# A change to a kernel

A Trainium2 kernel in raw Bass. Each change is traced through the code before it is run; then its result is given, and at the end why.

## The inputs

From the reference program:

~~~python
D_MODEL = 1024
BATCH = 1
SEQ = 256
DEPTH = 2
DEC_BATCH = 8
DEC_SEQ = 8
PAST_LEN = 2048
PAGE_SIZE = 128
D_MIX = D_MODEL
D_SSD = D_MIX // 2
SSD_HEAD_DIM = 64
N_SSD_HEADS = D_SSD // SSD_HEAD_DIM
N_SSD_GROUPS = 2
SSD_HEADS_PER_GROUP = N_SSD_HEADS // N_SSD_GROUPS
D_STATE = 128
CONV_W = 4
CONV_DIM = D_SSD + 2 * N_SSD_GROUPS * D_STATE
D_ATTN = D_MIX - D_SSD
HEAD_DIM = 64
N_Q_HEADS = D_ATTN // HEAD_DIM
N_KV_HEADS = 2
Q_PER_KV = N_Q_HEADS // N_KV_HEADS
KV_DIM = N_KV_HEADS * HEAD_DIM
WINDOW = 128
BLOCK = 128
ROPE_THETA = 10000.0
N_META = 16
META_PAD = (-N_META) % BLOCK
IN_DIM = D_SSD + CONV_DIM + N_SSD_HEADS + D_ATTN + 2 * KV_DIM
D_FF = 2816
N_EXPERTS = 8
TOP_K = 2
MOE_BLOCK = 128
N_DENSE = (DEPTH + 1) // 2
N_MOE = DEPTH // 2
EPS = 1e-6
NEG = -1e30
ATTN_SCALE = HEAD_DIM ** -0.5
kernel_name = 'hymba_ssd_swa_sink_moe_step'
~~~

The reference program's inputs, by name, type and shape:

~~~text
x_prompt: float32 [1, 256, 1024]
x_sample: float32 [8, 8, 1024]
state_ssm: float32 [2, 8, 8, 64, 128]
state_conv: float32 [2, 8, 3, 1024]
cache_meta_k: float32 [2, 8, 16, 2, 64]
cache_meta_v: float32 [2, 8, 16, 2, 64]
cache_win_k: float32 [2, 8, 128, 2, 64]
cache_win_v: float32 [2, 8, 128, 2, 64]
meta_tokens: float32 [16, 1024]
norm_mix_w: float32 [2, 1024]
w_in: float32 [2, 1024, 2312]
conv_w: float32 [2, 4, 1024]
conv_b: float32 [2, 1024]
dt_bias: float32 [2, 8]
a_log: float32 [2, 8]
d_skip: float32 [2, 8]
ssd_norm_w: float32 [2, 512]
q_norm_w: float32 [2, 64]
k_norm_w: float32 [2, 64]
sinks: float32 [2, 8]
attn_norm_w: float32 [2, 512]
w_out: float32 [2, 1024, 1024]
norm_ffn_w: float32 [2, 1024]
w_gate: float32 [1, 1024, 2816]
w_up: float32 [1, 1024, 2816]
w_down: float32 [1, 2816, 1024]
w_router: float32 [1, 1024, 8]
moe_w_gate: float32 [1, 8, 1024, 2816]
moe_w_up: float32 [1, 8, 1024, 2816]
moe_w_down: float32 [1, 8, 2816, 1024]
~~~

## The kernel

This version passes the check below. Parts that the changes do not touch are left out, as marked.

~~~python
from contextlib import ExitStack
import numpy as np
import concourse.bass as bass
from concourse import mybir
F32 = mybir.dt.float32
U32 = mybir.dt.uint32
I32 = mybir.dt.int32
ALU = mybir.AluOpType
ACT = mybir.ActivationFunctionType
AX = mybir.AxisListType
D = 1024
DK = D // 128
# ... lines 13 to 16 left out
NT = NP + SB * ST
TILES = ((0, 128), (128, 128), (256, NT - 256))
# ... lines 19 to 56 left out
R_MIX, R_FFN, R_CW, R_CB, R_SSD, R_ATT = 0, 8, 16, 48, 56, 60
def constants():
# ... lines 59 to 65 left out
    parts = {"ident": np.eye(128, dtype=np.float32)}
    parts["upper"] = np.concatenate([rows(upper[a:a + n, UPPER[i][0]:]) for i, (a, n) in enumerate(TILES)], 1)
    parts["lower"] = np.concatenate([rows(lower[a:a + n, :LOWER[i]]) for i, (a, n) in enumerate(TILES)], 1)
    parts["halves"] = np.kron(np.eye(2), np.ones((64, 64))).astype(np.float32)
# ... lines 70 to 90 left out
    last = np.concatenate([(j <= i) & (i - j < WIN), np.ones((128, META), bool)], 1)
# ... lines 92 to 96 left out
    parts["batch"] = rows(np.concatenate([np.zeros((NP - 256, SB)), np.kron(np.eye(SB), np.ones((ST, 1)))]).astype(np.float32))
# ... lines 98 to 124 left out
def weight_loads(a, l):
# ... lines 126 to 144 left out
    if l == 0:
# ... lines 146 to 149 left out
        for i in range(DOWN_SLABS):
            loads = []
            for half in range(2):
                mine = [(j, f) for j, (h, f) in enumerate(blocks[4 * i:4 * i + 4]) if h == half]
# ... lines 154 to 160 left out
def hymba_step(nc, a, o):
# ... lines 162 to 164 left out
    for n, loads in enumerate(fixed):
# ... lines 166 to 171 left out
    with scope:
# ... lines 173 to 176 left out
        bank = [scope.enter_context(nc.psum_tensor(f"bank{i}", [128, 512], F32)) for i in range(8)]
# ... lines 178 to 184 left out
        arena = sb("arena", arena_cols)
# ... lines 186 to 189 left out
        xg_rows = nc.dram_tensor("xg_rows", [(PASSES * EXPERTS + 1) * SLOTS, D], F32, kind="Internal").ap()
        y_rows = nc.dram_tensor("y_rows", [(PASSES * EXPERTS + 1) * SLOTS, D], F32, kind="Internal").ap()
# ... lines 192 to 198 left out
        ident, halves, turn, cosT, sinT, iota = (C(x) for x in ("ident", "halves", "turn", "cos", "sin", "iota"))
# ... lines 200 to 205 left out
        def take(n):
            at[0] += n
            assert at[0] <= arena_cols, at[0]
            return arena[:, at[0] - n:at[0]]
# ... lines 210 to 229 left out
        tmp2 = [arena[:, at[0] - 2048 + 1008 * i:at[0] - 2048 + 1008 * (i + 1)].rearrange("p (j t) -> p j t", j=3)
# ... lines 231 to 262 left out
        h0_third = arena[:, at[0]:at[0] + 1024]
# ... lines 264 to 269 left out
        rstd = take(NT)
        rstd_m = take(NT)
        wdt = take(64).rearrange("p (k n) -> p k n", k=DK)
        xtok_in = arena[:, 9 * NT:9 * NT + 3 * D]
        xtok_in = xtok_in.rearrange("p (i n) -> p i n", i=3)
        squares = [arena[:, at9:at9 + DK * NT].rearrange("p (k t) -> p k t", k=DK) for at9 in (9 * NT + DK * RAWC + DK * NPAD, 9 * NT + DK * RAWC)]
        squares = [squares[0], squares[1], squares[0], squares[0]]
        hidT = arena[:, 0:FC * NT].rearrange("p (f t) -> p f t", f=FC)
        HALF = NT // 2
        up_s = arena[:, 7392:7392 + 2 * NT].rearrange("p (c t) -> p c t", c=2)
        gate_s = arena[:, 16888:16888 + 2 * NT].rearrange("p (c t) -> p c t", c=2)
        wsum = [[arena[:, a0 + 512 * i:a0 + 512 * i + 512].rearrange("p (k n) -> p k n", k=4) for i in range(3)] for a0 in (8896, 11464)]
        tsum = [arena[:, a0:a0 + 4 * HALF].rearrange("p (k t) -> p k t", k=4) for a0 in (13000, 15040, 15712)]
        p1, u2, u3, u4 = (arena[:, a0:a0 + HALF] for a0 in (13672, 16384, 16552, 16720))
        PRODUCTS = ((1, 2, 3), (4, 0, 5))
        rstd_f = rstd_m
        hn_tok = arena[:, 0:3072].rearrange("p (i n) -> p i n", i=3)
        x_tok = arena[:, 3072:6144].rearrange("p (i n) -> p i n", i=3)
        hid_ = arena[:, 6144:6144 + FC * SLOTS]
        xg_ = arena[:, 8944:8944 + DK * SLOTS]
        ytok = arena[0:SLOTS, 9840:9840 + D]
        yT = arena[:, 10864:10864 + DK * SLOTS]
        pick = arena[:, 10864:10864 + 3 * SLOTS].rearrange("p (i s) -> p i s", i=3)
        last_pick = arena[:, 11300:11300 + 3 * SLOTS].rearrange("p (i s) -> p i s", i=3)
        last_rows = arena[0:SLOTS, 8608:8608 + NT]
        xrows = arena[0:SLOTS, 13300:13300 + D]
        blank = arena[0:SLOTS, 10440:10440 + D]
        ysum = arena[:, 14400:14400 + 6 * D].rearrange("p (i c n) -> p i c n", i=3, c=2)
        gsil = [arena[:, 11760 + GROUP * SLOTS * i:11760 + GROUP * SLOTS * (i + 1)] for i in range(2)]
        route = arena[:, 12700:13100]
        w_row = arena[:, 14400:14400 + D]
        ranks = arena[:, 13120:13248]
        logitsT = arena[:, 13300:13300 + NT]
        rstd_t = arena[:, 13110:13113]
        def R(i, n=24, w=8):
            return route[:, i:i + n].rearrange("p (i e) -> p i e", e=w)
        sm = [0]
        def little(n):
            sm[0] += n
# ... lines 309 to 314 stand in the diff
        sink_s = [little(2) for _ in range(LAYERS)]
        dtb = [little(8) for _ in range(LAYERS)]
        alog = [little(8) for _ in range(LAYERS)]
        nega = little(8)
        dt = little(24).rearrange("p (i h) -> p i h", i=3)
        dta = little(24).rearrange("p (i h) -> p i h", i=3)
        dw = [little(24) for _ in range(5)]
        cstok = little(24).rearrange("p (i h) -> p i h", i=3)
        wdec = little(24).rearrange("p (i h) -> p i h", i=3)
        sink_c = [little(2) for _ in range(LAYERS)]
        nsink = [little(18) for _ in range(LAYERS)]
        nsink_s = [little(2) for _ in range(LAYERS)]
        nm, es, sums = little(18), little(18), little(18)
        nm_s, es_s, sums_s = little(2), little(2), little(2)
        rstd_y = little(2)
        csrow = rstd[0:8, :]
        ones = sb("ones", 128)
        slab_here = [sem(f"slab_here{i}") for i in range(RING)]
        slab_free = sem("slab_free")
        ident_here, const_here, tokens_here, params_here, small_here, sinks_here = (
            sem(x) for x in ("ident_here", "const_here", "tokens_here", "params_here", "small_here", "sinks_here"))
        conv_rows_here, caches_here, router_here = sem("conv_rows_here"), [sem(f"caches_here{i}") for i in range(2)], sem("router_here")
        h0_here = [sem(f"h0_here{i}") for i in range(4)]
        states_stored, kv_stored, outputs_stored = [sem(f"states_stored{i}") for i in range(2)], sem("kv_stored"), sem("outputs_stored")
        set_up, params_psum = sem("set_up"), sem("params_psum")
        xin_psum, xT_ready = sem("xin_psum"), sem("xT_ready")
        squares_ready, squares_added, sum_psum, rstd_ready, hn_ready = (sem(x) for x in ("squares_ready", "squares_added", "sum_psum", "rstd_ready", "hn_ready"))
        prev_psum, prev_ready = sem("prev_psum"), sem("prev_ready")
        proj_psum, proj_dve, proj_raw, proj_z = sem("proj_psum"), sem("proj_dve"), sem("proj_raw"), sem("proj_z")
        qksq_ready, qksum_psum, qkrstd_ready, qkn_ready, rot_psum, qk_ready = (
# ... lines 345 to 375 left out
        dve_step, act_step = sem("dve_step"), sem("act_step")
# ... lines 377 to 385 left out
        def _(sp):
            xp, xs, mt = a["x_prompt"][0], a["x_sample"].rearrange("b t d -> (b t) d"), a["meta_tokens"]
            sp.dma_start(xtok_in[0:META, 0, :], mt).then_inc(tokens_here, 16)
            sp.dma_start(xtok_in[META:128, 0, :], xp[0:112, :]).then_inc(tokens_here, 16)
            sp.dma_start(xtok_in[:, 1, :], xp[112:240, :]).then_inc(tokens_here, 16)
            sp.dma_start(xtok_in[0:16, 2, :], xp[240:256, :]).then_inc(tokens_here, 16)
            sp.dma_start(xtok_in[16:80, 2, :], xs).then_inc(tokens_here, 16)
            for n, loads in enumerate(fixed):
# ... lines 394 to 428 left out
                    e = sp.value_load(crowded[0:1, 1 + RANK_AT[k]:2 + RANK_AT[k]], min_val=0, max_val=EXPERTS - 1)
                else:
                    e = 0
                expert_slabs(k, e, RANK_AT[k + 1] if k < EXPERTS - 1 else None)
            fullest = sp.value_load(crowded[0:1, 0:1], min_val=0, max_val=8 * NT)
            yp, ys = o["y_prompt"][0], o["y_sample"].rearrange("b t d -> (b t) d")
            def outputs(done):
                sp.wait_ge(summed, done + 1)
                sp.dma_start(yp[0:112, :], x_tok[META:128, 0, :]).then_inc(tokens_stored, 16)
                sp.wait_ge(summed, done + 2)
                sp.dma_start(yp[112:240, :], x_tok[:, 1, :]).then_inc(tokens_stored, 16)
                sp.wait_ge(summed, done + 3)
                sp.dma_start(yp[240:256, :], x_tok[0:16, 2, :]).then_inc(tokens_stored, 16)
                sp.dma_start(ys, x_tok[16:80, 2, :]).then_inc(tokens_stored, 16)
            outputs(0)
            sp.wait_ge(tokens_stored, 16 * 4)
            with sp.If(fullest > 0):
                expert_rows(EXPERTS - 1, EXPERTS)
                with sp.Fori(1, PASSES) as b:
                    with sp.Fori(0, EXPERTS) as e:
                        expert_slabs(b * EXPERTS + e, e, b * EXPERTS + e + 1)
                outputs(3)
                sp.wait_ge(tokens_stored, 16 * 8)
        @block.gpsimd
        def _(pool):
            pool.memset(ones[:, :], 1.0).then_inc(set_up, 1)
            pool.memset(small[:, :], 0.0).then_inc(set_up, 1)
            pool.wait_ge(set_up, 2)
            pool.memset(eps, EPS).then_inc(set_up, 1)
            with nc.allow_non_contiguous_dma(reason="small tables"):
# ... lines 459 to 465 stand in the diff
                def sample_caches(l, half):
                    bs = slice(4 * half, 4 * half + 4)
                    pool.dma_start(winK[half], a["cache_win_k"][l, bs].rearrange("b w g d -> w b (g d)")).then_inc(caches_here[half], 16)
                    pool.dma_start(winV[half], a["cache_win_v"][l, bs].rearrange("b w g d -> w b (g d)")).then_inc(caches_here[half], 16)
                def meta_caches(l):
                    pool.dma_start(metK[:, :], a["cache_meta_k"][l].rearrange("b w g d -> (b w) (g d)")).then_inc(caches_here[0], 16)
                    pool.dma_start(metV[:, :, :], a["cache_meta_v"][l].rearrange("(h b) w g d -> (b w) h (g d)", h=2)).then_inc(caches_here[0], 16)
                def load_conv_rows(l):
                    pool.dma_start(conv_rows[0:24, :], a["state_conv"][l].rearrange("b r n -> (b r) n")).then_inc(conv_rows_here, 16)
                def load_tables(l):
                    for g in range(2):
                        half = slice(64 * g, 64 * g + 64)
                        pool.dma_start(qkw[2 * l][half, :], a["k_norm_w"][l].rearrange("(d o) -> d o", o=1)).then_inc(small_here, 16)
                        pool.dma_start(qkw[2 * l + 1][half, :], a["q_norm_w"][l].rearrange("(d o) -> d o", o=1)).then_inc(small_here, 16)
                        pool.dma_start(dskip[l][half, :], a["d_skip"][l][g:8:2].partition_broadcast(64)).then_inc(small_here, 16)
                    pool.dma_start(sinks[l], a["sinks"][l].partition_broadcast(128)).then_inc(small_here, 16)
                    pool.dma_start(dtb[l], a["dt_bias"][l].partition_broadcast(128)).then_inc(small_here, 16)
                    pool.dma_start(alog[l], a["a_log"][l].partition_broadcast(128)).then_inc(small_here, 16)
                load_conv_rows(0)
                pool.wait_ge(set_up, 3)
                pool.wait_ge(xin_psum, 4)
                load_tables(0)
                pool.wait_ge(proj_psum, 1)
                for l in range(LAYERS):
                    if l:
                        pool.wait_ge(hid_ready, 1)
                        load_conv_rows(l)
                        pool.wait_ge(small_here, 16 * 9 * l)
                        load_tables(l)
                        pool.memset(blank[:, :], 0.0).then_inc(set_up, 1)
                        pool.wait_ge(set_up, 4)
# ... lines 497 to 560 left out
                for i, (t0, n) in enumerate(TILES):
# ... lines 562 to 571 left out
                def rows_back(rows, paced=False):
                    for i, (t0, n) in enumerate(TILES):
# ... lines 574 to 584 left out
                with pool.If(fullest > 0):
                    with pool.Fori(1, PASSES) as b:
                        with pool.Fori(0, EXPERTS) as e:
                            expert_rows(b * EXPERTS + e, b * EXPERTS + e, b * EXPERTS + e - 1)
                    pool.wait_ge(placed, 5)
                    rows_back(more_of)
                    for i in range(3):
                        pool.wait_ge(y_here[i], 64)
            pool.wait_ge(outputs_stored, 16 * LAYERS * (2 + 2 * (3 + SB)))
            pool.wait_ge(kv_stored, 32 * LAYERS)
            for i in range(2):
                pool.wait_ge(states_stored[i], 64 * LAYERS)
        @block.tensor
        def _(pe):
            mm = nc.tensor.matmul
            owed = [0]
            def pay(ins):
                if owed[0]:
                    ins.then_inc(slab_free, 1)
                    owed[0] -= 1
                return ins
            def half_rows(i, half):
                t0, n = TILES[i]
                where = bank[((2, 5, 4), (6, 1, 2))[half][i]]
                for k in range(4 * half, 4 * half + 4):
                    ins = nc.tensor.transpose(where[0:n, 128 * (k % 4):128 * (k % 4) + 128], xT[:, k, t0:t0 + n], ident)
                ins.then_inc(xtok_psum, 1)
            def norm_sums(n):
                first = FOLDED[n]
# ... lines 614 to 620 stand in the diff
                i.then_inc(sum_psum, 1)
            pe.wait_ge(ident_here, 16)
            pe.wait_ge(set_up, 3)
            pe.wait_ge(tokens_here, 80)
            for k in range(DK):
                if k >= 4:
                    pe.wait_ge(xT_ready, k - 3)
                for i, (t0, n) in enumerate(TILES):
                    ins = nc.tensor.transpose(bank[1 + k % 4][:, t0:t0 + n], xtok_in[0:n, i, 128 * k:128 * k + 128], ident[0:n, 0:n])
                ins.then_inc(xin_psum, 1)
            pe.wait_ge(params_here, 16 * 7 * LAYERS)
# ... lines 632 to 643 stand in the diff
                        ins = mm(out, w[:, k, c0:c0 + 128], hnT[:, k, :], start=(k == 0), stop=(k == DK - 1))
                        if k < DK - 1:
                            pay(ins)
                    return ins
                def sl(n):
                    return slab(s0 + n).rearrange("p (k n) -> p k n", k=DK)
                wait_slab(pe, s0)
                vdt = slab(s0)[:, 0:DK * 136].rearrange("p (k n) -> p k n", k=DK)
                for i, (t0, n) in enumerate(TILES):
                    for k in range(DK):
                        if i == 0:
                            pe.wait_ge(hn_ready, 8 * 2 * l + k + 1)
                        ins = mm(bank[1][0:n, 136 * i:136 * i + 136], hnT[:, k, t0:t0 + n], vdt[:, k, :], start=(k == 0), stop=(k == DK - 1))
                ins.then_inc(proj_psum, 1)
                owed[0] += 1
                wait_slab(pe, s0 + 1)
                column_chunk(bank[2][:, 0:NT], slab(s0 + 1)[:, 0:DK * 128].rearrange("p (k n) -> p k n", k=DK), 0).then_inc(proj_psum, 1)
                owed[0] += 1
                for c in range(4):
                    if c >= 2:
                        pe.wait_ge(proj_dve, 7 * l + (2 if c == 2 else 3))
                    for k in range(DK):
                        if c == 0 and k % 4 == 0:
                            wait_slab(pe, s0 + 2 + k // 4)
                        w = slab(s0 + 2 + k // 4).rearrange("p (k n) -> p k n", k=4)[:, k % 4, :]
                        for g in range(2):
                            ins = mm(bank[1 + (2 + c) % 4][64 * g:64 * g + 64, 0:NT], w[:, 256 * g + 64 * c:256 * g + 64 * c + 64], hnT[:, k, :], start=(k == 0), stop=(k == DK - 1))
                        if k < DK - 1:
                            pay(ins)
                    ins.then_inc(proj_psum, 1)
# ... lines 674 to 702 left out
                def running_sums():
                    pe.wait_ge(dt_dve, 3 * (l + 1))
                    for i, (t0, n) in enumerate(TILES):
                        mm(bank[6][0:8, UPPER[i][0]:NT], dta[0:n, i, :], upper[0:n, UOFF[i]:UOFF[i] + NT - t0], start=(i == 0), stop=(i == 2), skip_group_check=True)
                    for j, (j0, nj) in enumerate(TILES):
                        for i in range(j + 1):
                            n = TILES[i][1]
                            c0 = UOFF[i] + j0 - UPPER[i][0]
                            mm(bank[5][0:nj, 8 * j:8 * j + 8], upper[0:n, c0:c0 + nj], dta[0:n, i, :], start=(i == 0), stop=(i == j))
                    for j, (j0, nj) in enumerate(TILES):
                        for i in range(j, 3):
                            n = TILES[i][1]
# ... lines 715 to 717 left out
                def key_rows():
                    pe.wait_ge(qk_ready, 5 * l + 1)
                    for i, (t0, n) in enumerate(TILES):
                        ins = nc.tensor.transpose(bank[7][0:n, 128 * i:128 * i + 128], qk[:, 0, t0:t0 + n], ident)
# ... lines 722 to 737 left out
                def turn_probs(hd):
                    P, T = probs_of[hd % 2], bank[5 + hd % 2]
                    pe.wait_ge(exp_ready, 8 * l + hd + 1)
                    nc.tensor.transpose(T[:, 0:128], P[:, 0:128], ident)
                    nc.tensor.transpose(T[:, 128:256], P[:, 128:256], ident)
                    nc.tensor.transpose(T[:, 256:384], P[:, 256:384], ident).then_inc(probT_psum, 1)
# ... lines 744 to 763 left out
                def turn_last_probs():
                    pe.wait_ge(c_exp_ready, l + 1)
                    wait_probT(7)
                    for g in range(2):
                        ins = nc.tensor.transpose(bank[6][:, 128 * g:128 * g + 128], cprob[:, g, 0:128], ident)
                    ins.then_inc(c_probT_psum, 1)
                    pe.wait_ge(s_KT_ready, 2 * l + 1)
                    for g in range(2):
                        nc.tensor.transpose(bank[5][0:16, 256 * g:256 * g + 128], cprob[:, g, 128:144], ident)
                        ins = nc.tensor.transpose(bank[5][0:16, 256 * g + 128:256 * g + 256], cprob[:, g, 144:160], ident)
# ... lines 774 to 784 left out
                def meta_keys():
                    pe.wait_ge(caches_here[0], 64 * (l + 1))
                    pe.wait_ge(qkrstd_ready, 5 * (l + 1))
                    nc.tensor.transpose(bank[3][:, 0:128], metK[:, :], ident).then_inc(keys_psum, 1)
                def window_keys(half):
# ... lines 790 to 794 left out
                    for b in range(4):
                        ins = nc.tensor.transpose(bank[5 + half][:, 128 * b:128 * b + 128], winK[half][:, b, :], ident)
# ... lines 797 to 815 left out
                def turn_sample_probs(half):
# ... lines 817 to 827 left out
                    for g in range(2):
                        nc.tensor.transpose(T[:, 128 * g:128 * g + 128], sprob[:, g, win:win + 128], ident)
                        nc.tensor.transpose(U[0:80, 128 * g:128 * g + 128], sprob[:, g, new:new + 80], ident)
                        ins = nc.tensor.transpose(U[0:64, 256 + 128 * g:384 + 128 * g], sprob[:, g, met:met + 64], ident)
                    ins.then_inc(s_probT_psum, 1)
                def turn_tails(half):
# ... lines 834 to 838 left out
                    for k in range(4 * half, 4 * half + 4):
                        ins = nc.tensor.transpose(bank[7][0:27, 128 * (k % 4):128 * (k % 4) + 128], tail_cols[:, k, :], ident)
# ... lines 841 to 896 left out
                def token_rows(out, chunks, i):
                    t0, n = TILES[i]
                    for c, k in enumerate(chunks):
                        ins = nc.tensor.transpose(out[0:n, 128 * c:128 * c + 128], xbc[:, k, t0:t0 + n], ident)
                    return ins
                def pairs_of_tokens(g):
                    for j, (j0, nj) in enumerate(TILES):
# ... lines 904 to 906 left out
                def states_turned(pr):
# ... lines 908 to 911 left out
                    for b in range(SB):
                        ins = nc.tensor.transpose(bank[(2, 7)[b // 4]][:, 128 * (b % 4):128 * (b % 4) + 128], h0[pr][:, b, :], ident)
# ... lines 914 to 928 left out
                def outputs_of_pair(pr):
# ... lines 930 to 933 left out
                    for hh in range(2):
                        h = 2 * pr + hh
                        pe.wait_ge(M_ready, 8 * l + h + 1)
                        for j, (j0, nj) in enumerate(TILES):
# ... lines 938 to 957 left out
                def group_sums(g):
                    pe.wait_ge(mixsq_ready, 3 * l + 2 + g)
                    for c in range(2):
                        ins = mm(bank[1][:, 0:NT], ones[:, :], group_squares[:, c, :], start=(c == 0), stop=(c == 1))
# ... lines 962 to 993 left out
                for i in range(2):
                    pe.wait_ge(tok_ready, 5 * l + 3 + i)
                    for c in range(4):
                        ins = nc.tensor.transpose(bank[(1, 7)[i]][:, 128 * c:128 * c + 128], ytile[i][:, 128 * c:128 * c + 128], ident)
                    ins.then_inc(yturn_psum, 1)
                nc.tensor.transpose(bank[0][:, 256:384], yrest, ident).then_inc(yturn_psum, 1)
# ... lines 1000 to 1003 left out
                for c in range(4):
                    ins = mm(bank[6][:, 0:80], ones[:, :], att_squares[:, c, :], start=(c == 0), stop=(c == 3))
# ... lines 1006 to 1069 left out
                if l:
# ... lines 1071 to 1076 left out
                    for i, (t0, n) in enumerate(TILES):
                        ins = mm(bank[7][0:n, 8 * i:8 * i + 8], logitsT[:, t0:t0 + n], C("expert"), start=True, stop=True)
                    ins.then_inc(logit_psum, 1)
                pe.wait_ge(xT_ready, 8 + 16 * l + 7)
                norm_sums(2 * l + 1)
# ... lines 1082 to 1132 left out
            for j in range(3):
                nj = TILES[j][1]
                for i in range(j, 3):
                    n = TILES[i][1]
                    after = lower[0:n, LOFF[1] + 128:LOFF[1] + 128 + nj] if i == j else ones[0:n, 0:nj]
                    ins = mm(bank[7][0:nj, 32 + 8 * j:40 + 8 * j], after, m[0:n, i, :], start=(i == j), stop=(i == 2))
            ins.then_inc(count_psum, 1)
            pe.wait_ge(rstd_ready, 4)
            for i, (t0, n) in enumerate(TILES):
                ins = mm(bank[0][0:n, 400 + i:401 + i], rstd_f[0:1, t0:t0 + n], ones[0:1, 0:1], start=True, stop=True)
            ins.then_inc(count_psum, 1)
            half_rows(0, 1)
            for i in range(3):
                n = TILES[i][1]
                ins = mm(bank[3][:, 0:8], ones[0:n, :], m[0:n, i, :], start=(i == 0), stop=(i == 2))
# ... lines 1148 to 1152 left out
            for c in range(DK):
# ... lines 1154 to 1157 left out
                for i, (t0, n) in enumerate(TILES):
# ... lines 1159 to 1164 left out
            def turn_rows(k, rows):
                pe.wait_ge(xrows_here, 16 * k + 16)
                for c in range(DK):
                    ins = nc.tensor.transpose(bank[c // 4][:, rows * (c % 4):rows * (c % 4) + rows], xrows[0:rows, 128 * c:128 * c + 128], ident[0:rows, 0:rows])
# ... lines 1169 to 1172 left out
            def expert_pass(k, rows, rows_next, first=False):
# ... lines 1174 to 1200 left out
                if first:
                    pe.wait_ge(last_picked, 1)
                    for i, (t0, n) in enumerate(TILES):
                        ins = nc.tensor.transpose(bank[0][0:ROWS_AT[-1], t0:t0 + n], last_pick[0:n, i, 0:ROWS_AT[-1]], ident[0:n, 0:n])
# ... lines 1205 to 1229 left out
                for c in range(DK):
                    ins = nc.tensor.transpose(bank[(2, 7)[c // 4]][0:rows, 128 * (c % 4):128 * (c % 4) + 128], yT[:, rows * c:rows * c + rows], ident)
# ... lines 1232 to 1239 left out
            for i, (t0, n) in enumerate(TILES):
                for half in range(2):
                    mm(bank[(3, 4, 5, 6, 2, 7)[2 * i + half]][0:n, :], last_rows[0:ROWS_AT[-1], t0:t0 + n], ytok[0:ROWS_AT[-1], 512 * half:512 * half + 512], start=True, stop=True).then_inc(last_psum, 1)
# ... lines 1243 to 1252 left out
        def _(act):
            step = [0]
            def link(ins):
                step[0] += 1
                ins.then_inc(act_step, 1)
                act.wait_ge(act_step, step[0])
            f = nc.scalar.activation
            def exp_and_ln():
                nc.scalar.preload_act_table_set("natural_log_exp_and_others")
            def silu_table():
                nc.scalar.preload_act_table(ACT.Silu)
            with nc.allow_non_contiguous_dma(reason="small tables"):
                act.dma_start(ident, a["const"][:, 0:128]).then_inc(ident_here, 16)
                prow = conv_[:, 128:256]
                for l in range(LAYERS):
                    r = PARAM_ROWS * l
                    def row(r0, n, src):
                        act.dma_start(prow[r + r0:r + r0 + n, :], src).then_inc(params_here, 16)
                    row(R_MIX, 8, a["norm_mix_w"][l].rearrange("(k p) -> k p", p=128))
                    row(R_FFN, 8, a["norm_ffn_w"][l].rearrange("(k p) -> k p", p=128))
                    row(R_CW, 32, a["conv_w"][l].rearrange("w (k p) -> (w k) p", p=128))
                    row(R_CB, 8, a["conv_b"][l].rearrange("(k p) -> k p", p=128))
                    row(R_SSD, 4, a["ssd_norm_w"][l].rearrange("(k p) -> k p", p=128))
                    for g in range(2):
                        act.dma_start(prow[r + R_ATT:r + R_ATT + 4, 64 * g:64 * g + 64],
                                       a["attn_norm_w"][l][256 * g:256 * g + 256].rearrange("(c d) -> c d", d=64)).then_inc(params_here, 16)
            def half_rows(i, half):
                act.wait_ge(xtok_psum, 3 * half + i + 1)
                n = TILES[i][1]
                f(x_tok[0:n, i, 512 * half:512 * half + 512], bank[((2, 5, 4), (6, 1, 2))[half][i]][0:n, :], ACT.Copy).then_inc(xtok_act, 1)
            def norm(n, out):
                for k in range(DK):
                    act.wait_ge(xT_ready, 8 * n + k + 1)
                    f(squares[n][:, k, :], xT[:, k, :], ACT.Square).then_inc(squares_ready, 1)
                if n == 3:
                    half_rows(0, 0)
# ... lines 1289 to 1299 stand in the diff
                        act.wait_ge(decay_exp, 8 * l + 2 * pr)
                    act.dma_start(decay_rows, head_sums_kept[l, 2 * pr:2 * pr + 2].rearrange("h t -> (h t)").partition_broadcast(128)).then_inc(decay_rows_here, 16)
                def squared(n):
                    act.wait_ge(proj_dve, 7 * l + 3 + n)
                    if n >= 2:
                        act.wait_ge(qk_ready, 5 * l + n - 1)
                    f(tmp2[n % 2][:, 0, :], qk[:, n, :], ACT.Square).then_inc(qksq_ready, 1)
                def head_rstd(n):
                    t = tmp2[n % 2][:, 1, :]
                    act.wait_ge(qksum_psum, 5 * l + n + 1)
                    link(f(t, bank[3][:, 0:NT], ACT.Ln, scale=1.0 / 64, bias=eps))
                    f(t, t, ACT.Exp, scale=-0.5).then_inc(qkrstd_ready, 1)
                def raw_chunk(j):
                    act.wait_ge(proj_psum, 18 * l + 7 + j)
                    if j == 0:
                        act.wait_ge(prev_ready, l + 1)
                    src = bank[1 + j % 2]
                    f(raw[:, j, 3:NP + 3], src[:, 0:NP], ACT.Copy)
                    f(raw[:, j, S0:NPAD].rearrange("p (b t) -> p b t", t=ST + 3)[:, :, 3:ST + 3],
                      src[:, NP:NT].rearrange("p (b t) -> p b t", t=ST), ACT.Copy).then_inc(proj_raw, 1)
                    act.wait_ge(proj_raw, 16 * l + 2 * j + 1)
                    p = PARAM_ROWS * l + j
                    f(conv[:, j, 0:NCONV], raw[:, j, 0:NCONV], ACT.Identity, scale=params[:, p + R_CW:p + R_CW + 1],
                      bias=params[:, p + R_CB:p + R_CB + 1]).then_inc(proj_raw, 1)
                def z_chunk(c):
                    act.wait_ge(proj_psum, 18 * l + 15 + c)
                    f(zs[:, c, :], bank[1 + c % 2][:, 0:NT], ACT.Copy if c < 2 else ACT.Silu).then_inc(proj_z, 1)
                def xbc_chunks(k):
                    f(xbc[:, k:k + 2, 0:NP], conv[:, k:k + 2, 0:NP], ACT.Silu)
                    for c in (k, k + 1):
                        ins = f(xbc[:, c, NP:NT].rearrange("p (b t) -> p b t", t=ST), samples_of_conv(conv, c), ACT.Silu)
                    ins.then_inc(xbc_ready, 2)
                def exps(hd):
                    P, n = probs_of[hd % 2], 2 * hd
                    act.wait_ge(negmax_ready, 8 * l + hd + 1)
                    f(P[:, 0:128], P[:, 0:128], ACT.Exp, scale=-1.0, bias=nm[:, n:n + 1], accum_out=sums[:, n:n + 1])
                    f(P[:, 128:384], P[:, 128:384], ACT.Exp, scale=-1.0, bias=nm[:, n + 1:n + 2], accum_out=sums[:, n + 1:n + 2]).then_inc(exp_ready, 1)
                def probsT(hd):
# ... lines 1338 to 1340 left out
                    f(probsT_of[hd % 2][:, :], bank[5 + hd % 2][:, 0:384], ACT.Copy).then_inc(probT_odd, 1)
                def last_exps():
                    act.wait_ge(c_negmax_ready, 2 * l + 1)
                    for g in range(2):
                        ins = f(cprob[:, g, :], cprob[:, g, :], ACT.Exp, scale=-1.0, bias=nm[:, 16 + g:17 + g], accum_out=sums[:, 16 + g:17 + g])
                    ins.then_inc(c_exp_ready, 1)
                    act.wait_ge(c_negmax_ready, 2 * (l + 1))
                    f(es, es, ACT.Exp).then_inc(es_ready, 1)
                def sample_exps(half):
                    act.wait_ge(s_negmax_ready, 2 * l + half + 1)
                    for g in range(2):
                        f(es_s[:, g:g + 1], nm_s[:, g:g + 1], ACT.Exp, bias=sink_s[l][:, g:g + 1])
                        ins = f(sprob[:, g, :], sprob[:, g, :], ACT.Exp, scale=-1.0, bias=nm_s[:, g:g + 1], accum_out=sums_s[:, g:g + 1])
                    ins.then_inc(s_exp_ready, 1)
                def sample_probsT(half):
# ... lines 1356 to 1359 left out
                    f(sprobT_new[0:80, :], bank[5 if half else 0][0:80, 0:256], ACT.Copy)
                    f(sprobT_met, bank[5 if half else 0][0:64, 256:512], ACT.Copy).then_inc(s_probT_act, 1)
                def token_rstd():
                    for i in range(2):
                        act.wait_ge(ytile_ready, 2 * l + i + 1)
                        ins = f(junk, ytile[i], ACT.Square, accum_out=rstd_y[:, i:i + 1])
                        link(ins)
                    link(f(rstd_y, rstd_y, ACT.Ln, scale=1.0 / 512, bias=eps))
                    f(rstd_y, rstd_y, ACT.Exp, scale=-0.5).then_inc(ysq_ready, 1)
                squared(0)
                act.wait_ge(dt_dve, 3 * l + 1)
                f(nega, alog[l], ACT.Exp)
                f(dw[1], dw[1], ACT.Exp, scale=-1.0).then_inc(dt_act, 1)
                for u in range(24):
# ... lines 1374 to 1381 left out
                    if u == 1:
                        act.wait_ge(dt_dve, 3 * l + 2)
                        f(dw[3], dw[2], ACT.Ln).then_inc(dt_act, 1)
# ... lines 1385 to 1388 left out
                    if u == 4:
                        act.wait_ge(cs_psum, l + 1)
                        act.wait_ge(cs_ready, l + 1)
                        f(wdec[:, 0:2, :], bank[5][:, 24:40].rearrange("p (i h) -> p i h", i=2), ACT.Exp)
                        f(wdec[0:80, 2, :], bank[5][0:80, 40:48], ACT.Exp).then_inc(wdec_ready, 1)
# ... lines 1394 to 1396 left out
                    if u == 15:
                        act.wait_ge(s_KT_psum, 2 * l + 1)
                        f(winKT, bank[5][:, :], ACT.Copy).then_inc(s_KT_ready, 1)
                    if u == 16:
                        act.wait_ge(c_probT_psum, 2 * l + 2)
                        f(cprobT_few, bank[5][0:16, :], ACT.Copy).then_inc(c_few_ready, 1)
# ... lines 1403 to 1424 left out
                def decays(pr):
                    if pr >= 2:
                        act.wait_ge(ypair_psum, 4 * l + pr - 1)
                    for hh in range(2):
# ... lines 1429 to 1431 left out
                        for j, (i0, ni) in enumerate(PAIRS):
                            ins = f(E[:, POFF[j]:POFF[j] + ni], R[:, i0:i0 + ni], ACT.Relu, scale=-1.0, bias=cstok[:, j, h:h + 1])
                        step[0] += 1
                        ins.then_inc(act_step, 1)
                        f(grow[pr % 2][:, hh, :], R[:, NP:NT], ACT.Exp)
                        f(carry[64 * hh:64 * hh + 64, pr, :], R[64 * hh:64 * hh + 64, NP + 7:NT:8], ACT.Exp)
                        act.wait_ge(act_step, step[0])
                        f(E[:, 0:PCOLS], E[:, 0:PCOLS], ACT.Exp, scale=-1.0).then_inc(decay_exp, 1)
                def states_turned(pr):
# ... lines 1441 to 1443 left out
                    f(h0T[pr % 2][:, 0:4, :], bank[2][:, :].rearrange("p (b n) -> p b n", b=4), ACT.Copy).then_inc(h0T_act, 1)
                def group_norm(g):
                    act.wait_ge(y_ready, 8 * l + 4 * (g + 1))
                    act.wait_ge(mixsum_psum, 3 * l + 1 + g)
                    f(group_squares, mixT[:, 2 * g:2 * g + 2, :], ACT.Square).then_inc(mixsq_ready, 1)
                    act.wait_ge(mixsum_psum, 3 * l + 2 + g)
                    act.wait_ge(mix_ready, 8 * l + 4 + 2 * g)
                    link(f(rstd_m, bank[1][:, 0:NT], ACT.Ln, scale=1.0 / 256, bias=eps))
                    f(rstd_m, rstd_m, ACT.Exp, scale=-0.5).then_inc(mixrstd_ready, 1)
# ... lines 1453 to 1455 left out
                f(att_squares, mixT[:, 4:8, 256:NT], ACT.Square).then_inc(mixsq_ready, 1)
                states_turned(0)
                act.wait_ge(mixsum_psum, 3 * l + 1)
                link(f(rstd_m[:, 0:80], bank[6][:, 0:80], ACT.Ln, scale=1.0 / 512, bias=eps))
                f(rstd_m[:, 0:80], rstd_m[:, 0:80], ACT.Exp, scale=-0.5).then_inc(mixrstd_ready, 1)
# ... lines 1461 to 1472 left out
                norm(2 * l + 1, rstd_f)
# ... lines 1474 to 1481 left out
            f(R(96, 3, 1)[:, :, 0], R(96, 3, 1)[:, :, 0], ACT.Exp).then_inc(gates_exp, 1)
            def rows_turned(k, rows):
                act.wait_ge(xg_psum, 2 * k + 5)
                f(xg_[:, 0:4 * rows], bank[0][:, 0:4 * rows], ACT.Copy).then_inc(xg_ready, 1)
            def expert_pass(k, rows, rows_next):
# ... lines 1487 to 1492 left out
                f(yT[:, 0:4 * rows], bank[5][:, 0:4 * rows], ACT.Copy).then_inc(yT_ready, 1)
                if rows_next:
                    rows_turned(k, rows_next)
                act.wait_ge(y_psum, 2 * k + 1)
                f(ytok[0:rows, 0:512], bank[2][0:rows, :], ACT.Copy).then_inc(ytok_ready, 1)
            silu_table()
            for c in range(DK):
                act.wait_ge(xg_psum, c // 2 + 1)
                p = PARAM_ROWS + R_FFN + c
                ins = f(xg_[:, ROWS_AT[0] * c:ROWS_AT[0] * c + ROWS_AT[0]], bank[(0, 5, 4, 3)[c // 2]][:, ROWS_AT[0] * (c % 2):ROWS_AT[0] * (c % 2) + ROWS_AT[0]], ACT.Identity, scale=params[:, p:p + 1])
            ins.then_inc(xg_ready, 2)
            for k in range(EXPERTS):
                expert_pass(k, ROWS_AT[k], ROWS_AT[k + 1] if k < EXPERTS - 1 else 0)
            act.wait_ge(placed, 3)
            fullest = act.value_load(crowded[0:1, 0:1], min_val=0, max_val=8 * NT)
            with act.If(fullest > 0):
                rows_turned(EXPERTS - 1, SLOTS)
                with act.Fori(1, PASSES) as b:
                    with act.Fori(0, EXPERTS) as e:
                        expert_pass(b * EXPERTS + e, SLOTS, SLOTS)
        @block.vector
        def _(dve):
            v = nc.vector
            step = [0]
            def link(ins):
                step[0] += 1
                ins.then_inc(dve_step, 1)
                dve.wait_ge(dve_step, step[0])
            dve.wait_ge(set_up, 3)
            for k in range(DK):
                dve.wait_ge(xin_psum, k + 1)
                v.tensor_copy(xT[:, k, :], bank[1 + k % 4][:, 0:NT]).then_inc(xT_ready, 1)
# ... lines 1525 to 1531 stand in the diff
                                           op0=ALU.mult, op1=ALU.mult).then_inc(hn_ready, 1)
            for l in range(LAYERS):
                P0 = PARAM_ROWS * l
                if l:
                    dve.wait_ge(down_psum, 8)
                    dve.wait_ge(rows_blank, 32)
                dve.wait_ge(xT_ready, 8 if l == 0 else 24)
                link(v.memset(raw[:, :, 0:3], 0.0))
                dve.wait_ge(prev_psum, l + 1)
# ... lines 1541 to 1547 stand in the diff
                vdt = bank[1][:, 0:3 * 136].rearrange("p (i n) -> p i n", i=3)
                v.tensor_copy(vtok[:, 0:2, :], vdt[:, 0:2, 0:128])
                v.tensor_copy(vtok[0:80, 2, :], vdt[0:80, 2, 0:128]).then_inc(proj_dve, 1)
                raw_dt = dw[0]
                v3 = [w.rearrange("p (i h) -> p i h", i=3) for w in dw]
                v.tensor_tensor(v3[0][:, 0:2, :], vdt[:, 0:2, 128:136], bc(dtb[l], 1, 2), ALU.add)
                v.tensor_tensor(v3[0][0:80, 2, :], vdt[0:80, 2, 128:136], dtb[l][0:80, :], ALU.add).then_inc(proj_dve, 1)
                dve.wait_ge(proj_dve, 7 * l + 2)
                link(v.tensor_scalar(dw[1], raw_dt, -1.0, None, ALU.mult))
                v.tensor_tensor(dw[1], dw[1], raw_dt, ALU.max).then_inc(dt_dve, 1)
                for n in range(5):
                    dve.wait_ge(proj_psum, 18 * l + 2 + n)
                    v.tensor_copy(qk[:, n, :], bank[1 + (1 + n) % 4][:, 0:NT]).then_inc(proj_dve, 1)
                def softplus():
                    dve.wait_ge(dt_dve, 3 * l + 2)
                    link(v.tensor_scalar(dw[4], dw[2], -1.0, 1e-30, ALU.add, ALU.max))
                    link(v.reciprocal(dw[4], dw[4]))
                    link(v.tensor_tensor(dw[4], dw[4], dw[1], ALU.mult))
                    dve.wait_ge(dt_act, 2 * (l + 1))
                    link(v.tensor_tensor(dw[4], dw[4], dw[3], ALU.mult))
                    link(v.tensor_scalar(dw[3], dw[2], 1.0, None, ALU.is_equal))
                    link(v.tensor_tensor(dw[3], dw[3], dw[1], ALU.mult))
                    link(v.tensor_tensor(dw[4], dw[4], dw[3], ALU.add))
                    link(v.scalar_tensor_tensor(out=dt.rearrange("p i h -> p (i h)"), in0=raw_dt, scalar=0.0, in1=dw[4], op0=ALU.max, op1=ALU.add))
                    link(v.tensor_tensor(dta, dt, bc(nega, 1, 3), ALU.mult))
                    v.tensor_scalar(dta, dta, -1.0, None, ALU.mult).then_inc(dt_dve, 1)
                def sink_tables():
                    dve.wait_ge(sinks_here, 16 * 20 * (l + 1))
                    for g in range(2):
# ... lines 1577 to 1599 left out
                def masked(hd):
# ... lines 1601 to 1604 left out
                    v.tensor_tensor_reduce(out=P[:, 0:128], in0=S[:, 0:128], in1=C("mask0"), scale=-1.0, scalar=nsink[l][:, n:n + 1],
                                           op0=ALU.add, op1=ALU.min, accum_out=nm[:, n:n + 1])
                    v.tensor_tensor_reduce(out=P[:, 128:384], in0=S[:, 128:384], in1=C("mask1"), scale=-1.0, scalar=nsink[l][:, n + 1:n + 2],
                                           op0=ALU.add, op1=ALU.min, accum_out=nm[:, n + 1:n + 2]).then_inc(negmax_ready, 1)
# ... lines 1609 to 1613 left out
                def last_masked():
                    dve.wait_ge(c_score_psum, l + 1)
                    for g in range(2):
                        ins = v.tensor_tensor_reduce(out=cprob[:, g, :], in0=bank[3 + g][:, 0:160], in1=C("mask_c"), scale=-1.0, scalar=nsink[l][:, 16 + g:17 + g],
                                                     op0=ALU.add, op1=ALU.min, accum_out=nm[:, 16 + g:17 + g])
# ... lines 1619 to 1629 left out
                def sample_masked(half):
# ... lines 1631 to 1636 left out
                    for g in range(2):
                        ins = v.tensor_tensor_reduce(out=sprob[:, g, :], in0=bank[3 + g][:, 0:272], in1=mask, scale=-1.0, scalar=nsink_s[l][:, g:g + 1],
                                                     op0=ALU.add, op1=ALU.min, accum_out=nm_s[:, g:g + 1])
# ... lines 1640 to 1723 left out
                for i, (t0, n) in enumerate(TILES):
# ... lines 1725 to 1727 left out
                def token_pairs(g):
                    dve.wait_ge(cb_psum, 2 * l + g + 1)
                    for j, (j0, nj) in enumerate(TILES):
# ... lines 1731 to 1842 left out
                if l == 0:
# ... lines 1844 to 1888 left out
                    normed(2 * l + 1, l, R_FFN, rstd_f)
# ... lines 1890 to 1911 left out
            link(v.tensor_tensor(route[:, 300:316], ident[:, 0:META], iota[:, 0:META], ALU.mult))
# ... lines 1913 to 1946 left out
            for i, (t0, n) in enumerate(TILES):
# ... lines 1948 to 1989 left out
            for i, (t0, n) in enumerate(TILES):
# ... lines 1991 to 2003 left out
            for i, (t0, n) in enumerate(TILES):
                ins = v.tensor_scalar(last_pick[0:n, i, 0:ROWS_AT[-1]], iota[0:n, 1:ROWS_AT[-1] + 1], slot_last[0:n, i:i + 1], g_last[0:n, i:i + 1], ALU.is_equal, ALU.mult)
            ins.then_inc(last_picked, 1)
            def weighted_rows(i, c, ready):
                n = TILES[i][1]
# ... lines 2009 to 2035 left out
            for i, (t0, n) in enumerate(TILES):
# ... lines 2037 to 2076 left out
    arrays, ins, outs = {}, {}, {}
# ... lines 2078 to 2080 left out
        ins[name] = nc.dram_tensor(f"in_{name}", x.shape, F32, kind="ExternalInput").ap()
# ... lines 2082 to 2088 left out
~~~

## The check

Each version is built for the chip and then run in the instruction-level simulator with its race detector on. The run must end, and the outputs must be finite and agree with the reference within bounds. A version can fail by a data race, a semaphore race, a deadlock, NaN or inf, wrong values, a read of memory that it has not written, or a refusal by the build. The simulator fills memory that was never written with NaN and refuses most reads of bytes that still belong to an earlier tile. The race detector takes semaphore waits and drains, with what follows from them, as order. Queue order serves between TensorE's matmuls and transposes, except in the row-tile case below; on another engine it does not order a compute instruction's write after an earlier compute instruction's read, whatever the distance. It also counts as data races, when nothing orders them, two engines on one PSUM bank and 32-partition quadrant, reads included; two matmuls from different row tiles of one tiling mode into one bank and quadrant; and two Pool instructions in which different Q7 cores both read or both write the same 16 partitions, the cores being counted from each operand's start partition. A wait on an engine's compute instruction covers its earlier compute instructions. Most reads of SBUF or PSUM bytes last written under another tensor's name are refused, padding included.

## Change 1, to the kernel above

~~~diff
--- before.py
+++ after.py
@@ -309,6 +309,8 @@
             assert sm[0] <= 512
             return small[:, sm[0] - n:sm[0]]
         eps = little(1)
+        token_rstd_0 = little(3)
+        token_squares, token_diag = (arena[:, a0:a0 + 3 * n].rearrange("p (i n) -> p i n", i=3) for a0, n in ((8896, D), (11968, 128)))
         qkw = [little(1) for _ in range(4)]
         dskip = [little(4) for _ in range(LAYERS)]
         sinks = [little(8) for _ in range(LAYERS)]
@@ -459,7 +461,7 @@
                 def fold_squares(n):
                     sq = squares[n]
                     for k in range(1, FOLDED[n] + 1):
-                        pool.wait_ge(squares_ready, DK * n + k + 1)
+                        pool.wait_ge(squares_ready, DK * (n - 1) + k + 1)
                         if k > 1:
                             pool.wait_ge(squares_added, sum(FOLDED[:n]) + k - 1)
                         nc.gpsimd.tensor_tensor(sq[:, 0, :], sq[:, 0, :], sq[:, k, :], ALU.add).then_inc(squares_added, 1)
@@ -614,7 +616,7 @@
                 if first:
                     pe.wait_ge(squares_added, sum(FOLDED[:n + 1]))
                 for k in (0, *range(first + 1, DK)):
-                    pe.wait_ge(squares_ready, DK * n + k + 1)
+                    pe.wait_ge(squares_ready, DK * (n - 1) + k + 1)
                     i = mm(bank[0][:, 0:NT], ones[:, :], squares[n][:, k, :], start=(k == 0), stop=(k == DK - 1))
                     if k < DK - 1:
                         pay(i)
@@ -632,12 +634,18 @@
             nc.tensor.transpose(bank[7][:, 0:128], conv_[:, 128:256], ident).then_inc(params_psum, 1)
             for l in range(LAYERS):
                 s0 = FIRST[l]
-                norm_sums(2 * l)
+                if l:
+                    norm_sums(2 * l)
                 pe.wait_ge(conv_rows_here, 16 * (l + 1))
                 pe.wait_ge(xT_ready, 8 if l == 0 else 24)
                 for k in range(DK):
                     ins = nc.tensor.transpose(bank[1][:, 24 * k:24 * k + 24], conv_rows[0:24, 128 * k:128 * k + 128], ident[0:24, 0:24])
                 ins.then_inc(prev_psum, 1)
+                if l == 0:
+                    pe.wait_ge(rstd_ready, 1)
+                    for i, (t0, n) in enumerate(TILES):
+                        ins = mm(bank[0][:, t0:t0 + n], ones[0:n, :], token_diag[0:n, i, 0:n], start=True, stop=True)
+                    ins.then_inc(sum_psum, 1)
                 pe.wait_ge(prev_ready, l + 1)
                 def column_chunk(out, w, c0):
                     for k in range(DK):
@@ -1289,11 +1297,25 @@
                 act.wait_ge(sum_psum, n + 1)
                 link(f(out, bank[0][:, 0:NT], ACT.Ln, scale=1.0 / D, bias=eps))
                 f(out, out, ACT.Exp, scale=-0.5).then_inc(rstd_ready, 1)
+            def norm_of_token_rows():
+                act.wait_ge(set_up, 3)
+                act.wait_ge(ident_here, 16)
+                act.wait_ge(tokens_here, 80)
+                for i, (t0, n) in enumerate(TILES):
+                    ins = f(token_squares[0:n, i, :], xtok_in[0:n, i, :], ACT.Square, accum_out=token_rstd_0[0:n, i:i + 1])
+                link(ins)
+                link(f(token_rstd_0, token_rstd_0, ACT.Ln, scale=1.0 / D, bias=eps))
+                link(f(token_rstd_0, token_rstd_0, ACT.Exp, scale=-0.5))
+                for i, (t0, n) in enumerate(TILES):
+                    ins = f(token_diag[0:n, i, 0:n], ident[0:n, 0:n], ACT.Copy, scale=token_rstd_0[0:n, i:i + 1])
+                ins.then_inc(rstd_ready, 1)
             for l in range(LAYERS):
                 exp_and_ln()
                 if l:
                     act.wait_ge(rows_blank, 32)
-                norm(2 * l, rstd)
+                    norm(2 * l, rstd)
+                else:
+                    norm_of_token_rows()
                 def decay_rows_wanted(pr):
                     act.wait_ge(sums_kept, 16 * (l + 1))
                     if pr:
@@ -1525,7 +1547,10 @@
             dve.wait_ge(params_psum, 1)
             link(v.tensor_copy(params[:, :], bank[7][:, 0:128]))
             def normed(n, l, r0, scale):
-                dve.wait_ge(rstd_ready, n + 1)
+                if n:
+                    dve.wait_ge(rstd_ready, n + 1)
+                else:
+                    dve.wait_ge(sum_psum, 1)
                 for k in range(DK):
                     c = PARAM_ROWS * l + r0 + k
                     v.scalar_tensor_tensor(out=hnT[:, k, :], in0=xT[:, k, :], scalar=params[:, c:c + 1], in1=scale,
@@ -1541,7 +1566,7 @@
                 for r in range(3):
                     ins = v.tensor_copy(raw[:, :, S0 + r:S0 + r + 78:11], bank[1][:, 0:192].rearrange("p (k b r) -> p k b r", k=DK, r=3)[:, :, :, r])
                     (ins.then_inc(prev_ready, 1) if r == 2 else None)
-                normed(2 * l, l, R_MIX, rstd)
+                normed(2 * l, l, R_MIX, rstd if l else bank[0][:, 0:NT])
                 dve.wait_ge(small_here, 16 * 9 * (l + 1))
                 link(v.tensor_scalar(qkw[2 * l + 1], qkw[2 * l + 1], 0.125, None, ALU.mult))
                 dve.wait_ge(proj_psum, 18 * l + 1)
~~~

### Trace

1. The hunks in order.
 - `token_rstd_0 = little(3)` takes three columns of `small`. `token_squares` is arena 8896 to 11968 and `token_diag` is arena 11968 to 12352.
 - Pool `fold_squares` waits on `squares_ready` with base `DK * (n - 1)`.
 - PE `norm_sums` has the same new base.
 - PE skips `norm_sums(0)`. After `prev_psum` it waits `rstd_ready` 1, runs three matmuls into `bank[0]` and increments `sum_psum`.
 - ACT gets `norm_of_token_rows`, which reads `xtok_in`, `ident` and `eps`, writes the three new buffers and increments `rstd_ready`. It replaces `norm(0, rstd)`.
 - DVE `normed(0)` waits `sum_psum` 1 and takes `in1` from `bank[0][:, 0:NT]`.

2. Sizes. NP is 16 + 256 = 272 and SB*ST is 64, so NT is 336 and the tiles hold 128, 128 and 80 tokens. `xtok_in` starts at 9*336 = 3024 and ends at 6096.

3. Does the new base of `squares_ready` count right? `norm(0)` no longer runs, so norm 1 makes increments 1 to 8, norm 2 makes 9 to 16 and norm 3 makes 17 to 24. The waits ask for 8(n-1)+k+1: 1 to 8 for n=1, up to 24 for n=3. This closes.

4. Does `squares_added` still reach `sum(FOLDED[:n + 1])`? Pool's printed path before `pool.wait_ge(proj_psum, 1)` holds no fold call, and `proj_psum` 1 needs norm 0. A nonzero `FOLDED[0]` would have hung the kernel before the change, so it is 0 and the sums do not move.

5. `rstd_ready` gets one increment from the last diagonal copy, so its totals stay. `sum_psum` gets one from the new matmuls; norm 1 still waits 2. PE gives `prev_psum` before it waits on `rstd_ready`. ACT's wait needs only `set_up`, `ident_here` and `tokens_here`, so no cycle forms.

6. Values. `accum_out=token_rstd_0[0:n, i:i + 1]` gives the sum of squares of token t0+p. Rows 80 to 127 of column 2 come from Pool's memset of `small`, which `set_up` 3 covers, so Ln sees 0 + eps and stays finite. The Ln and Exp are each followed by `link`, and the squares too: the link on the third Square covers the earlier two. The diagonal is `ident` times rstd. With `ones[0:n, :]` as stationary operand, out[m, t] is rstd[t] on all 128 partitions. The `ones` memset is under `set_up` 3, which PE has awaited.

7. Do three `start=True` matmuls in one bank lose data? They write columns 0:128, 128:256 and 256:336. The Trainium skill's PSUM page says the first-matmul flag clears bits and not data, so finished disjoint columns survive. Nothing accumulates later. This closes.

8. Is the PSUM operand legal and safe? `scalar_tensor_tensor` has `in0=xT` in SBUF and `in1` in PSUM, one PSUM tensor input. `bank[0]` must stay untouched until hn 8. PE's next matmuls go to `bank[1]`, and the k=7 one waits `hn_ready` 8; everything later on PE follows it. ACT's next PSUM read waits for `qksum_psum`. `bank[0]` closes on the printed lines.

9. What lived at 8896 to 12352? `squares[0]` begins at 9*NT + DK*RAWC + DK*NPAD and was written at this same time before. The span beyond its end is allotted by lines left out, so no claim is made there.

10. The moved read: ACT now reads `xtok_in[0:n, i, :]` through all 1024 columns of each tile, arena 3024 to 6096. Before, only PE read it. Who writes those bytes next? `squares[1]` starts at `9 * NT + DK * RAWC`, and `squares[0]` adds `DK * NPAD`. That places a DK by RAWC region at 3024, the start of `xtok_in`, followed by the conv region. The takes themselves are left out, but the placement can be tested: `prow = conv_[:, 128:256]` is loaded by ACT's DMAs with no order against the token loads, so a conv at 3024 would put it on 3152 to 3280, inside `xtok_in`. The passing code could not do that. The region at 3024 is therefore `raw`, with row width RAWC.

11. `raw` must hold column NPAD-1, where `raw[:, j, S0:NPAD]` ends. Eight samples of ST+3 = 11 columns after NP+3 = 275 give NPAD = 363, so RAWC is at least 363. Chunk 0 has its columns 0 to 2 at arena 3024 to 3026, which is tile 0 of `xtok_in`; chunk 3 lies near 4113 or later, within tiles 1 or 2.

12. DVE writes there in layer 0: `link(v.memset(raw[:, :, 0:3], 0.0))`, then the strided `tensor_copy` of previous conv rows at `raw[:, :, S0 + r:...]`. Which waits precede the memset? `set_up` 3, `xin_psum` 1 to 8, `params_psum` 1, DVE's own `dve_step` 1, and `xT_ready` 8. These cover PE's transposes out of `xtok_in` and DVE's own copies.

13. Does any of them follow from ACT's Squares? `params_psum` comes from PE after `params_here`, which counts DMAs that ACT issued earlier; a DMA's completion says nothing of a later Square. `xin_psum` needs only `tokens_here`, `ident_here`, `set_up` and `xT_ready`. The `prev_psum` wait sits after the memset, and PE increments it before `pe.wait_ge(rstd_ready, 1)`. The first event that carries ACT's completion to DVE is `sum_psum` 1, awaited inside `normed`, after the memset and the raw copies.

14. Could order come back from the other side? ACT waits on `set_up`, `ident_here`, `tokens_here` and its own `act_step`, none of which DVE increments. So nothing orders ACT's read of arena 3024 and the DVE memset of it, either way. The overview page of the Trainium skill says that engines run independently unless a semaphore stands between them. Time makes overwriting unlikely for tile 0, but the detector needs order, not likelihood.

15. The other hazards there: PE's and ACT's joint reads of `xtok_in` are SBUF reads and harmless. PE reads `token_diag` after `rstd_ready` 1, and ACT writes it once. `rstd` is left unwritten in layer 0 by the norm; `csrow` is a view of it, whose writer is not printed.

16. Weighing: counts, arithmetic and `bank[0]` use hold. The fault is the new ACT read of `xtok_in` against DVE's early memset and copies into `raw`, unordered on every schedule and met before any output. Its only unprinted premise is the place of `raw`, which steps 10 and 11 support. The forecast is a data race.

Verdict before the run: it fails with a data race (chance of passing: 9 in 100).

### Result

The version failed with a data race.

~~~text
RaceCondition: Single-core race (core 0)
WRITE(arena) without proper synchronization with prior op READ(arena) which is Activation instruction #17, but this WRITE is only synchronized with Activation instructions through #0.
Prior Instruction I-17997 : ACT Activation out=[dt.float32@arena_set+9920:[[20736, 128], [1, 1024]], dt.float32@small_set+2:[[512, 128], [1, 1]]] in=[dt.float32@arena_set+4048:[[20736, 128], [1, 1024]], 0, 1, 0] func=ActivationFunctionType.Square 
Current Instruction I-19009 : DVE Memset wait:S[xT_ready]>=8 out=[dt.float32@arena_set+3024:[[20736, 128], [371, 8], [1, 3]]] mode=Const constant=0  update:S[dve_step]++1
~~~

## Trying a fix

Steps 12 to 14 found it: the DVE `Memset` at arena 3024 waits `xT_ready` 8, while ACT's Square #17 reads `xtok_in` from arena 4048 over 1024 columns. The step of 371 puts chunk 3 at 4137. DVE needs `rstd_ready` 1 before both raw writes.

~~~diff
--- before.py
+++ after.py
@@ -1562,4 +1562,6 @@
                     dve.wait_ge(rows_blank, 32)
                 dve.wait_ge(xT_ready, 8 if l == 0 else 24)
+                if l == 0:
+                    dve.wait_ge(rstd_ready, 1)
                 link(v.memset(raw[:, :, 0:3], 0.0))
                 dve.wait_ge(prev_psum, l + 1)
~~~

`rstd_ready` 1 rises on ACT's last diagonal copy, after all three Squares, so the memset and strided copies follow them. ACT reaches it without DVE, and PE's `prev_psum` comes independently, so no cycle forms. No count or space changes. The remaining risk is unprinted: arena 11584 to 12352 lies beyond `squares[0]`, and an early load such as that of `conv_rows` could live there. That leaves moderate doubt beside a firm cure. Chance of passing: 80 in 100.

The patched version passed the check.

The pass confirms that the early wait closes the race and that no deadlock follows; the patched version was not run on a chip. It cures the fault and keeps the whole change. "DVE needs `rstd_ready` 1" is too narrow: `act_step` 1, from `link(ins)` after the third Square, also follows the reads. The wait gives up overlap with Ln, Exp and the diagonal copies. The doubt about `conv_rows` was a guess at left-out lines.

## Why change 1 failed

The deciding rule is the check's: a write after another engine's read needs a semaphore wait between them, and the Trainium skill's overview calls unsynchronised access to the same memory a real hazard. Before the change PE was the printed reader of `xtok_in`, and `xin_psum` with `xT_ready` ordered it ahead of the memset. On a chip a late Square could read the zeros and give a wrong norm; whether timing produces this is not run.

The trace in hindsight. Steps 12 to 14 decided it, on the premise of steps 10 and 11 that `raw` starts at 3024. The message confirms that premise, and its row step agrees with "RAWC is at least 363". Step 8 went too far in naming ACT's next PSUM read, since some of what ACT does in its `u` loop is not printed. The pass of the patched version settles the doubt about the span at 8896 to 12352 for the simulator. No second fault was named.

To carry over. When a change gives an engine a new read of a buffer whose bytes another tensor reuses, check that the first later writer of those bytes, a small memset included, is ordered after that read by a semaphore or a drain; waits that covered the old reader do not by themselves cover the new one.
